# A change to a kernel

A Trainium2 kernel in raw Bass. Each change is traced through the code before it is run; then its result is given, and at the end why.

## The inputs

From the reference program:

~~~python
D_MODEL = 1024
BATCH = 1
SEQ = 512
DEPTH = 2
CHUNK = 64
ROPE_THETA = 10000.0
EPS = 1e-6
NEG = -1e30
N_BRANCH = 3
A_HEADS = 8
A_KV_HEADS = 2
A_HEAD_DIM = 64
A_WINDOW = 128
A_WIN_CHUNKS = A_WINDOW // CHUNK
A_WIDTH = A_HEADS * A_HEAD_DIM
A_KV_WIDTH = A_KV_HEADS * A_HEAD_DIM
B_HEADS = 4
B_KEY_DIM = 64
B_VAL_DIM = 128
B_GATE_RANK = 16
B_GATE_TAU = 16.0
B_KW = B_HEADS * B_KEY_DIM
B_WIDTH = B_HEADS * B_VAL_DIM
C_HEADS = 8
C_Q_RANK = 256
C_KV_RANK = 128
C_NOPE = 64
C_ROPE = 32
C_V = 64
C_WIDTH = C_HEADS * C_V
Q_BLOCK = 128
IN_SIZES = (
    A_WIDTH, A_KV_WIDTH, A_KV_WIDTH, A_WIDTH,
    B_KW, B_KW, B_WIDTH, B_GATE_RANK, B_WIDTH,
    C_Q_RANK, C_KV_RANK, C_ROPE, C_WIDTH,
    N_BRANCH * D_MODEL,
)
IN_WIDTH = sum(IN_SIZES)
kernel_name = "hybrid_swa_gla_mla_gated_merge"
_drawn_inputs = setup_inputs
def setup_inputs(seed: int = 0) -> dict:
    key = jax.random.key(seed)
    ks = jax.random.split(key, 18)
    f32 = jnp.float32
    def nrm(k, shape, scale):
        return jax.random.normal(k, shape, f32) * scale
    return {
        "x": nrm(ks[0], (BATCH, SEQ, D_MODEL), 1.0),
        "norm_g": 1.0 + nrm(ks[1], (DEPTH, D_MODEL), 0.02),
        "w_in": nrm(ks[2], (DEPTH, D_MODEL, IN_WIDTH), D_MODEL ** -0.5),
        "a_sinks": nrm(ks[3], (DEPTH, A_HEADS), 0.5),
        "w_oa": nrm(ks[4], (DEPTH, A_WIDTH, D_MODEL), A_WIDTH ** -0.5),
        "w_alpha": nrm(ks[5], (DEPTH, B_GATE_RANK, B_KW), B_GATE_RANK ** -0.5),
        "b_alpha": nrm(ks[6], (DEPTH, B_KW), 0.1),
        "b_head_g": 1.0 + nrm(ks[7], (DEPTH, B_VAL_DIM), 0.02),
        "w_ob": nrm(ks[8], (DEPTH, B_WIDTH, D_MODEL), B_WIDTH ** -0.5),
        "cq_g": 1.0 + nrm(ks[9], (DEPTH, C_Q_RANK), 0.02),
        "w_uq": nrm(ks[10], (DEPTH, C_Q_RANK, C_HEADS * (C_NOPE + C_ROPE)), C_Q_RANK ** -0.5),
        "ckv_g": 1.0 + nrm(ks[11], (DEPTH, C_KV_RANK), 0.02),
        "w_ukv": nrm(ks[12], (DEPTH, C_KV_RANK, C_HEADS * (C_NOPE + C_V)), C_KV_RANK ** -0.5),
        "w_oc": nrm(ks[13], (DEPTH, C_WIDTH, D_MODEL), C_WIDTH ** -0.5),
        "w_out": nrm(ks[14], (DEPTH, D_MODEL, D_MODEL), D_MODEL ** -0.5),
        "final_g": 1.0 + nrm(ks[15], (D_MODEL,), 0.02),
    }
def setup_inputs(seed=0):
    import zlib
    import numpy as np
    out = dict(_drawn_inputs(seed))
    spreads = {}
    factors = {'norm_g': 2.807,
     'a_sinks': 64.0,
     'b_alpha': 2.679,
     'b_head_g': 6.168,
     'cq_g': 8.0,
     'ckv_g': 8.0,
     'final_g': 8.214}
    for name, (base, spread) in spreads.items():
        noise = np.random.default_rng([zlib.crc32(name.encode()), seed]).standard_normal(out[name].shape)
        drawn = base * np.exp(spread * noise) if base else spread * noise
        out[name] = __import__('jax').numpy.asarray(drawn.astype(out[name].dtype))
    for name, factor in factors.items():
        out[name] = (out[name] * factor).astype(out[name].dtype)
    return out
~~~

## The kernel

This version passes the check below. Parts that the changes do not touch are left out, as marked.

~~~python
from contextlib import ExitStack
import numpy as np
import concourse.bass as bass
from concourse import mybir
F32 = mybir.dt.float32
F32R = mybir.dt.float32r
ALU = mybir.AluOpType
ACT = mybir.ActivationFunctionType
AX_X = mybir.AxisListType.X
DEPTH, D, S, CHUNK, P = 2, 1024, 512, 64, 128
EPS, NEG = 1e-6, -1e30
KT = D // P
TT = S // P
NC = S // CHUNK
A_HEADS, A_KV, A_DH = 8, 2, 64
GROUP = A_HEADS // A_KV
B_HEADS, B_DK, B_DV, B_RANK, B_TAU = 4, 64, 128, 16, 16.0
C_HEADS, C_QR, C_KVR, C_NOPE, C_ROPE, C_V = 8, 256, 128, 64, 32, 64
C_DH = C_NOPE + C_ROPE
A_SCALE, C_SCALE = A_DH ** -0.5, C_DH ** -0.5
BR = 512 // P
PX = 0
PC = [1, 2, 7]
PN1 = [3, 4, 5, 6]
PQA = [8, 9, 13, 14]
PQB = [10, 17]
PN2 = [11, 12, 15, 16]
PG = [18, 34, 53]
PM = [22, 38, 57]
PO = [30, 49, 65]
PUKV, PUQ = 46, 47
PW = 69
PIECES = 77
RAW = HL = 3
LATE = 2
TURN_PARTS, SP_PARTS, ACT_PARTS = 16, 8, 12
WARM = 6
def outputs_of(p):
    if p in PN1 or p in PN2:
        return 0
    if any(o <= p < o + 4 for o in PO):
        return 2
    return {PUKV: 8, PUQ: 3, PUQ + 1: 3}.get(p, 1)
def first_output(p):
    return sum(outputs_of(q) for q in range(p))
def act_reads(p, o):
    return (p == PUKV and o % 2 == 0) or (p, o) == (PUQ, 2) or p == PUQ + 1
def by_act(r):
    return sum(first_output(p) + o < r for p in (PUKV, PUQ, PUQ + 1) for o in range(outputs_of(p)) if act_reads(p, o))
def by_dve(r):
    return r - by_act(r)
def emptied_by(r):
    by_scalar = by_act(r + 1) > by_act(r)
    return not by_scalar, by_scalar
def signals_before(p):
    return sum(max(outputs_of(q), 1) for q in range(p))
def gate_index(p):
    for b in range(3):
        if PG[b] <= p < PG[b] + 4:
            return b, p - PG[b]
        if PM[b] <= p < PM[b] + 8:
            return b, 4 + p - PM[b]
    return None
C_SETS = (((1, 0, 0), (1, 1, 256)), ((0, 0, 0), (2, 0, 128)), ((0, 1, 0), (2, 1, 128)), ((3, 0, 0),), ((3, 1, 0),))
MIXED = (1, 2)
def make_schedule():
    todo = [("begin", 0)]
    def piece(*ps):
        for p in ps:
            for q in range(4):
                todo.append(("quarter", 4 * p + q))
    def half(p, n):
        todo.extend(("quarter", 4 * p + 2 * n + q) for q in range(2))
    def step(*names):
        for name, i in names:
            todo.append((name, i))
# ... lines 77 to 133 left out
    def quarters(n):
        for _ in range(min(n, len(fill))):
            q = fill.pop(0)
            todo.append(("quarter", q))
            g = gate_index(q // 4)
            if q % 4 == 3 and g is not None:
                b, j = g
                todo.append(("tanh", 12 * b + j))
                if 1 <= j < BR:
                    todo.append(("silu", BR * b + j - 1))
                if j == BR - 1:
                    todo.append(("silu", BR * b + j))
    fill = [4 * p + q for p in [*range(PO[0], PO[0] + 4), *range(PG[1], PG[1] + 12)] for q in range(4)]
    def spread(events):
        done = 0
        for at, *steps in events:
            quarters(at - done)
            done = at
            todo.extend(steps)
        quarters(len(fill))
# ... lines 154 to 209 left out
SCHEDULE = make_schedule()
def make_sends():
    ready = [("turn_a", 1), ("turn_a", 3)] + [("turn_c", y) for y in range(len(C_SETS))]
    behind = [("turn_a", 1), ("turn_a", 3), ("turn_c", 0), ("values_a", 0)] + [("value_c", y) for y in range(len(C_SETS) - 2)]
    sends = {}
    for n in range(len(ready)):
        at = max(SCHEDULE.index(ready[n]), SCHEDULE.index(behind[n]))
        quarter = [i for name, i in SCHEDULE[:at] if name == "quarter"][-1] + 1
        sends.setdefault(quarter // 4 + (2 if quarter % 4 < 2 else 3), []).append(n)
    return sends
SENDS = make_sends()
AUX = [s for s in SCHEDULE if s[0] in ("rms", "rstd_nat", "gla_end", "latent", "turn_ab")]
HEAD_ORDER = (0, 2, 1, 3)
G_X, G_BH, G_CQ, G_CKV, SINKS = 0, 8, 9, 11, 12
PARAMS = 20
IDENT, MEMBER = 0, 128
K_TABLE = 130
LATER = 130 + 2 * TT * C_ROPE // 2
CONSTS = LATER + P
class Signal:
    def __init__(self, ctx, nc, name, per_layer, before=0):
        self.sem = ctx.enter_context(nc.semaphore(name))
        self.per_layer, self.before = per_layer, before
    def at(self, layer, n):
        assert n > 0 or self.before > 0, "a wait on a register's value needs it above zero"
        return layer * self.per_layer + (self.before + max(n, 1 - self.before))
def build_hybrid_trunk(nc, x_t, pieces, params, alpha, tables, consts, final_g, out, k_rope_dram):
    with ExitStack() as ctx:
        def sb(name, shape, dt=F32):
            return ctx.enter_context(nc.sbuf_tensor(name, shape, dt))
        def sig(name, per_layer, before=0):
            return Signal(ctx, nc, name, per_layer, before)
        xt = sb("xt", [P, KT, S])
# ... lines 243 to 252 left out
        bank_a = sb("bank_a", [P, 6144])
# ... lines 254 to 257 left out
        work = sb("work", [P, 7, S])
        y_pre = sb("y_pre", [P, S])
        con = sb("con", [P, LATER])
# ... lines 261 to 265 left out
        rstd_nat = sb("rstd_nat", [P, TT])
        decay = sb("decay", [P, 2 * NC])
        neg_sink = sb("neg_sink", [P, A_HEADS])
        top = sb("top", [P, 2, A_HEADS])
        neg_top = sb("neg_top", [P, 2, A_HEADS])
        sink_exp = sb("sink_exp", [P, TT, A_HEADS])
        sums = sb("sums", [P, TT, A_HEADS])
        recip = sb("recip", [P, A_HEADS])
        ones, ident = ones_r[:, :].bitcast(F32), con[:, IDENT:IDENT + P]
        later, member = bank_a[:, 2048:2048 + P], con[:, MEMBER:MEMBER + 32]
        prob = [*(work[:, i, :] for i in range(3)), bank_a[:, 3072:3584]]
        blocks = work[:, 3:7, :].rearrange("p j (k h r) -> p j k h r", k=4, h=GROUP)
        turned = [bank_g[:, 0:2048], bank_g[:, 2048:4096], lat[:, 0:2048].bitcast(F32)]
        turned_a = [t.rearrange("p (c i k a r n) -> p c i k a r n", c=2, i=2, k=4, a=2, r=2) for t in turned]
        turned_o = turned[0].rearrange("p (i a r b q n) -> p a b i r q n", i=4, a=2, r=2, b=2, q=2)
        turned_c = [t.rearrange("p (i k h n) -> p i k h n", i=4, k=4, h=TT) for t in turned]
# ... lines 282 to 293 left out
        sq = [merged[:, 0, :], merged[:, 1, :]]
        sq_sum, ln_ms, ab1, k_rot = merged[:, 2, :], merged[:, 3, :], merged[:, 4, :], merged[0:C_ROPE, 5, :]
        lat_rstd = merged[:, 6, :]
        state = merged[:, 0:4, :].rearrange("p a (c j v) -> p (a c) j v", c=2, j=2)
        o_sq = [merged[:, 4 + b, :] for b in range(4)]
        warm = merged[:, 7, :]
        totals = work[:, 6, 0:256]
        o_nat = prob
        o_pre = [bank_a[:, 2048:2560], bank_a[:, 2560:3072]]
        head_ss, head_ln = sums[:, 0:2, :].rearrange("p a b -> p (a b)"), sums[:, 2:4, :].rearrange("p a b -> p (a b)")
        head_rs, head_tmp = sink_exp[:, 0:2, :].rearrange("p a b -> p (a b)"), sink_exp[:, 2:4, :].rearrange("p a b -> p (a b)")
        cos_r, sin_r = gates[:, 0, :], gates[:, 1, :]
        latent = gates[:, 2:5, :]
        k_ab = gates[:, 5, 0:TT * 48].rearrange("p (t n) -> p t n", t=TT)
        k_prod = gates[:, 5, TT * 48:TT * 112].rearrange("p (i t n) -> p i t n", i=4, t=TT)
        k_cos, k_sin = [con[:, K_TABLE + 64 * i:K_TABLE + 64 * i + 64].rearrange("p (t n) -> p t n", t=TT) for i in range(2)]
        dec = gates[:, 6:8, :].rearrange("p a (t n) -> p (a t) n", t=2)
        soft = gates[:, 8:10, :].rearrange("p a (t n) -> p (a t) n", t=2)
        log_a = gates[:, 10:12, :].rearrange("p a (t n) -> p (a t) n", t=2)
        log_hi, log_lo = (y[:, 0:2, :].rearrange("p a (t n) -> p (a t) n", t=2) for y in (y_hi, y_lo))
        ring = [ctx.enter_context(nc.psum_tensor(f"ring{i}", [P, S], F32)) for i in range(3)]
        quad = ctx.enter_context(nc.psum_tensor("nat", [P, 4, S], F32))
        nat = [quad[:, i, :] for i in range(4)]
        aux = ctx.enter_context(nc.psum_tensor("aux", [P, S], F32))
        o_bank = aux
        nat_gate = quad[:, :, 256:512]
        o_t = o_bank[:, :].rearrange("p (f n) -> p f n", f=BR)
        o_a = [o_t, *(nat[i].rearrange("p (f n) -> p f n", f=BR) for i in range(3))]
        def tokens_of(i, tile):
            if i - TT in MIXED:
                g = i - TT - MIXED[0]
                return tile[:, 2 * g:2 * g + 2, :].rearrange("p f (s r n) -> p s f r n", s=2, r=2)[:, :, :, 0, :]
            t = i if i < TT else C_SETS[i - TT if i == TT else n_sets - 1][0][0]
            return tile[:, 0:BR, t * P:(t + 1) * P]
        def pre_of(i):
            return y_pre[:, :].rearrange("p (s f n) -> p s f n", s=2, f=2) if i - TT in MIXED else \
                y_pre[:, :].rearrange("p (f n) -> p f n", f=BR)
# ... lines 331 to 333 left out
        HEADS = ((0, slice(0, 256)), (1, slice(0, 256)), (0, slice(256, 512)), (1, slice(256, 512)))
# ... lines 335 to 345 left out
        ACT_TILES = KT - LATE
# ... lines 347 to 350 left out
        aux_ready, aux_free = sig("aux_ready", len(AUX)), sig("aux_free", len(AUX), 1)
# ... lines 352 to 356 left out
        rope_out = sig("rope_out", 10)
        k_rope_saved, k_rope_placed = sig("k_rope_saved", 16), sig("k_rope_placed", 64)
        q_rope_placed = sig("q_rope_placed", 256)
        gla_soft = sig("gla_soft", 3)
        later_set, log_hi_set, log_lo_set = sig("later_set", 0), sig("log_hi_set", 1), sig("log_lo_set", 1)
        gate_in, gate_log, decay_in, dec_set = sig("gate_in", 1), sig("gate_log", 1), sig("decay_in", 1), sig("dec_set", 1)
        k_dec_set, v_a_set, v_b_set = sig("k_dec_set", TT), sig("v_a_set", TT), sig("v_b_set", TT)
        v_cleared, v_shifted = sig("v_cleared", 1), sig("v_shifted", 32)
        lat_sq, lat_acc, lat_rs = sig("lat_sq", 3), sig("lat_acc", 1), sig("lat_rs", 2)
        lat_norm, lat_hi_set, lat_lo_set = sig("lat_norm", 3), sig("lat_hi_set", 3), sig("lat_lo_set", 3)
        state_in, state_set = sig("state_in", 4), sig("state_set", 2 * NC)
        read_done, read_sq, head_sum = sig("read_done", 4), sig("read_sq", 4), sig("head_sum", 4)
        head_std, head_nat, head_blocks = sig("head_std", 1), sig("head_nat", 4), sig("head_blocks", 4)
# ... lines 370 to 379 left out
        POOL_PARTS = TURN_PARTS - ACT_PARTS
# ... lines 381 to 392 left out
        HALF = D // 2
# ... lines 394 to 401 left out
        NA = TT * A_KV
        LN_EXP, SQRT = "natural_log_exp_and_others", "sqrt_and_others"
        SETUP = 16 * 4
        block = ctx.enter_context(nc.Block())
        def place_blocks(engine, group, part, placed):
            i, j = divmod(part, 4)
            dst = turned[group if group < 2 else 2 - group % 2]
            engine.dma_start(dst[32 * j:32 * j + 32, S * i:S * i + S],
                             work[32 * i:32 * i + 32, 3 + j, :]).then_inc(placed.sem, 16)
        @block.sync
        def _(sp):
            for j in range(KT):
                sp.dma_start(xt[:, j, :], x_t[:, j, :]).then_inc(x_loaded[j].sem, 16)
                if j == 2:
                    for n in range(2, 4):
                        p, cols = HEADS[n]
                        sp.dma_start(raw[:, p, cols], pieces[p, :, cols]).then_inc(head_loaded[n].sem, 16)
                elif j in (3, 4):
                    sp.dma_start(raw[:, j - 3, 512:1024], pieces[j - 3, :, 512:1024]).then_inc(raw_loaded[j - 3].sem, 16)
# ... lines 421 to 427 left out
            for n in range(RAW + 1, DEPTH * PIECES):
# ... lines 429 to 451 left out
                for group in SENDS.get(p, ()):
                    sp.wait_ge(blocks_set.sem, blocks_set.at(layer, 4 * group + 4))
                    if group < 2:
                        sp.wait_ge(y_pre_set.sem, y_pre_set.at(layer, B_HEADS))
                    elif group > 2:
                        sp.wait_ge(value_done.sem, value_done.at(layer, TT + group - 3))
# ... lines 458 to 467 left out
                if layer == DEPTH - 1 and p == PW + 4:
                    sp.wait_ge(merge_lo.sem, merge_lo.at(layer, KT))
                    sp.dma_start(gain, final_g).then_inc(gain_loaded.sem, 16)
                sp.wait_ge(lo_split.sem, n - RAW + 1)
                sp.dma_start(raw[:, n % RAW, :], pieces[n]).then_inc(raw_loaded[n % RAW].sem, 16)
            for t in range(TT):
                sp.wait_ge(scaled_dve.sem, t + 1)
# ... lines 475 to 481 left out
        def _(pe):
            def project(layer, quarter):
# ... lines 484 to 502 left out
                for n in range(lo, hi):
                    o, k, kw = jobs[n]
                    if natural:
                        bank = nat[o]
                        start, stop = k == 0, k == KT - 1
                        if start:
                            if p in PN2:
                                pe.wait_ge(k_dec_set.sem, k_dec_set.at(layer, o + 1))
                                pe.wait_ge(v_a_set.sem, v_a_set.at(layer, o + 1))
                            elif o == 0:
                                pe.wait_ge(o_read.sem, o_read.at(layer, 0))
                        dst = bank[:, 0:width]
                        wv = slice(kw * width, (kw + 1) * width)
                        ops = [(act_hi[:, k, o * P:(o + 1) * P], whi[:, wv]),
                               (act_lo[:, k, o * P:(o + 1) * P], whi[:, wv]),
# ... lines 518 to 553 left out
                    elif p in PO and n == 0:
                        pe.wait_ge(y_lo_set.sem, y_lo_set.at(layer, BR * (PO.index(p) + 1)))
                    for i, (stationary, moving) in enumerate(ops):
                        mm = pe.matmul(dst, stationary, moving, start=start and i == 0, stop=stop and i == 2)
# ... lines 558 to 563 left out
                def row_tile(p, k, t, bank):
                    slot, ts = (layer * PIECES + p) % HL, slice(t * P, (t + 1) * P)
                    cols = slice(k % 2 * HALF, k % 2 * HALF + HALF)
                    pe.matmul(bank, act_hi[:, k, ts], w_hi[:, slot, cols], start=k == 0, stop=False)
                    pe.matmul(bank, act_lo[:, k, ts], w_hi[:, slot, cols], start=False, stop=False)
                    return pe.matmul(bank, act_hi[:, k, ts], w_lo[:, slot, cols], start=False, stop=k == KT - 1)
# ... lines 570 to 617 left out
            def aux_bank(layer, u):
                pe.wait_ge(aux_free.sem, aux_free.at(layer, u))
            def value_a(i, bank):
                for h in range(A_KV):
                    for c in range(2):
                        for r in range(2):
                            out_view = bank[r * 64:r * 64 + 64, 2 * h:2 * h + 2, c * 64:c * 64 + 64]
                            mm = pe.matmul(out_view.rearrange("p a (i n) -> p a i n", i=2),
                                           (v_as, v_a)[c][:, i, h * A_DH:(h + 1) * A_DH],
                                           turned_a[i // 2][:, c, :, 2 * (i % 2) + h, :, r, :].rearrange("p i a n -> p a i n"),
                                           start=True, stop=True)
                return mm
# ... lines 630 to 635 left out
            for layer in range(DEPTH):
                u = 0
                for name, i in SCHEDULE:
# ... lines 639 to 674 left out
                        pe.wait_ge(later_set.sem, 1)
                        pe.wait_ge(log_lo_set.sem, log_lo_set.at(layer, 1))
                        for t in range(TT):
                            pe.matmul(nat_gate[:, t, :], later_r[:, :], log_hi[:, t, :], start=True, stop=False)
                            mm = pe.matmul(nat_gate[:, t, :], later_r[:, :], log_lo[:, t, :], start=False, stop=True)
                        mm.then_inc(decay_in.sem, 1)
                    elif name == "gla_end":
                        aux_bank(layer, u)
                        if i == 0:
                            for t in range(TT):
                                mm = pe.matmul(aux[32 * t:32 * t + 32, 0:256], member, log_a[:, t, :], start=True, stop=True)
                        else:
                            for j in range(2):
                                mm = pe.transpose(aux[:, j * P:(j + 1) * P], totals[:, j * P:(j + 1) * P], ident)
                    elif name == "latent":
                        aux_bank(layer, u)
                        pe.wait_ge(lat_sq_lo.sem, lat_sq_lo.at(layer, i + 1))
                        pe.matmul(aux[:, :], ones_r[:, :], lat_hi[:, 2 * i, :], start=True, stop=False)
                        mm = pe.matmul(aux[:, :], ones_r[:, :], lat_lo[:, 2 * i, :], start=False, stop=True)
                    elif name == "gla_state":
# ... lines 695 to 705 left out
                    elif name == "gla_read":
                        pe.wait_ge(state_set.sem, state_set.at(layer, 2 * NC))
                        for t in range(TT):
                            for pair in range(2):
# ... lines 710 to 777 left out
        def _(act):
            def split_hi(layer, p):
                n = layer * PIECES + p
                act.wait_ge(raw_loaded[n % RAW].sem, 16 * (n // RAW + 1))
                act.wait_ge(proj_done.sem, proj_done.at(layer, signals_before(p - HL + 1) if p >= HL else p - HL + 1))
                nc.scalar.activation(w_hi[:, n % HL, :], raw[:, n % RAW, :], ACT.Copy).then_inc(hi_split.sem, 1)
            def rms_of(layer, u, place, dst, n, tmp):
                act.wait_ge(aux_ready.sem, aux_ready.at(layer, u + 1))
                nc.scalar.activation(tmp, aux[:, :], ACT.Ln, scale=1.0 / n, bias=eps[:, 0:1]).then_inc(log_set.sem, 1)
                act.wait_ge(log_set.sem, log_set.at(layer, place + 1))
                nc.scalar.activation(dst, tmp, ACT.Exp, scale=-0.5).then_inc(rough_set.sem, 1)
            def std_of(layer, u, dst, n):
                act.wait_ge(aux_ready.sem, aux_ready.at(layer, u + 1))
                nc.scalar.activation(dst, aux[:, :], ACT.Sqrt, scale=1.0 / n, bias=eps[:, 0:1]).then_inc(aux_free.sem, 1)
            def square(layer, n, buffer_used=True):
                if buffer_used:
                    act.wait_ge(x_acc.sem, x_acc.at(layer, n - 2))
                nc.scalar.activation(sq[n % 2], xt[:, (n - 1 - LATE) % KT, :], ACT.Square).then_inc(x_sq.sem, 1)
# ... lines 796 to 801 left out
            def split_x(layer, j):
                act.wait_ge(proj_free.sem, proj_free.at(layer, j + 1 - KT))
                if j < 6:
                    act.wait_ge(act_used.sem, act_used.at(layer, j // 2 - 2))
                elif j == 6:
                    act.wait_ge(proj_done.sem, proj_done.at(layer, 0))
                nc.scalar.activation(act_hi[:, j, :], xt[:, j, :], ACT.Copy,
                                     scale=par_all[:, layer, G_X + j:G_X + j + 1]).then_inc(x_hi.sem, 1)
            def head_hi_part(n):
                p, cols = HEADS[n]
                act.wait_ge(head_loaded[n].sem, 16)
                nc.scalar.activation(w_hi[:, p, cols], raw[:, p, cols], ACT.Copy).then_inc(head_hi.sem, 1)
# ... lines 814 to 829 left out
            for layer in range(DEPTH):
                u = 0
                for name, i in SCHEDULE:
# ... lines 833 to 837 left out
                    elif name == "quarter" and i % 4 == 3:
# ... lines 839 to 863 left out
                            act.wait_ge(aux_free.sem, aux_free.at(layer, AUX.index(("rstd_nat", 0)) + 1))
# ... lines 865 to 873 left out
                        if p >= PO[2] and p < PO[2] + 4:
                            for o in range(2):
                                j = 2 * (p - PO[2]) + o
                                act.wait_ge(merged_set.sem, merged_set.at(layer, KT + j + 1))
                                nc.scalar.activation(act_hi[:, j, :], merged[:, j, :], ACT.Copy,
                                                     scale=0.5).then_inc(merge_hi.sem, 1)
                        if layer + 1 < DEPTH and PW < p <= PW + KT - LATE:
                            act.wait_ge(proj_free.sem, proj_free.at(layer, by_dve(first_output(p))))
# ... lines 882 to 887 left out
                        if p == PQB[0]:
# ... lines 889 to 891 left out
                            act.dma_start(v_as[64:128, :, :], v_a[0:64, :, :]).then_inc(v_shifted.sem, 16)
                            act.wait_ge(aux_free.sem, aux_free.at(layer, AUX.index(("turn_ab", 0)) + 1))
                            act.dma_start(k_rope_dram, k_rot).then_inc(k_rope_saved.sem, 16)
                    elif name == "early":
                        act.wait_ge(x_acc.sem, x_acc.at(layer, LATE))
                        for n in range(2):
                            act.wait_ge(proj_free.sem, proj_free.at(layer, by_dve(first_output(PC[n]) + 1)))
                            nc.scalar.activation(sq[n], latent[:, n, :], ACT.Square).then_inc(lat_sq.sem, 1)
                    elif name == "turn_ab":
                        act.wait_ge(aux_ready.sem, aux_ready.at(layer, u + 1))
                        act.wait_ge(ones_row.sem, ones_row.at(layer, 1))
                        nc.scalar.activation(ab1[32:32 + B_RANK, :], aux[32:32 + B_RANK, :],
                                             ACT.Copy).then_inc(ab_turned.sem, 1)
                        nc.scalar.activation(k_rot, aux[0:C_ROPE, :], ACT.Copy).then_inc(aux_free.sem, 1)
                    elif name == "tanh":
                        b, j = divmod(i, 12)
# ... lines 908 to 911 left out
                    elif name == "sum_split":
                        act.wait_ge(x_acc.sem, x_acc.at(layer, LATE))
                        nc.scalar.activation(lat_hi[:, 1, :], sq_sum, ACT.Copy).then_inc(sum_hi.sem, 1)
                    elif name == "rms":
                        nc.scalar.preload_act_table_set(LN_EXP)
                        rms_of(layer, u, 0, rstd[:, :], D, ln_ms)
                    elif name == "gla_gate":
                        act.wait_ge(gate_in.sem, gate_in.at(layer, 1))
                        nc.scalar.activation(soft, nat_gate, ACT.Abs).then_inc(gla_soft.sem, 1)
                        act.wait_ge(gla_soft.sem, gla_soft.at(layer, 1))
                        nc.scalar.activation(soft, soft, ACT.Exp, scale=-1.0).then_inc(gla_soft.sem, 1)
                        act.wait_ge(gla_soft.sem, gla_soft.at(layer, 2))
                        nc.scalar.activation(soft, soft, ACT.Ln, bias=1.0).then_inc(gla_soft.sem, 1)
                        if layer == 0:
                            act.wait_ge(setup_loaded.sem, SETUP)
                            nc.scalar.activation(later_r[:, :], later, ACT.Copy).then_inc(later_set.sem, 1)
                        act.wait_ge(gate_log.sem, gate_log.at(layer, 1))
                        nc.scalar.activation(log_hi, log_a, ACT.Copy).then_inc(log_hi_set.sem, 1)
                    elif name == "gla_decay":
                        act.wait_ge(decay_in.sem, decay_in.at(layer, 1))
                        nc.scalar.activation(dec, nat_gate, ACT.Exp).then_inc(dec_set.sem, 1)
                    elif name == "gla_end":
                        act.wait_ge(aux_ready.sem, aux_ready.at(layer, u + 1))
                        if i == 0:
                            nc.scalar.activation(totals, aux[:, 0:256], ACT.Copy).then_inc(aux_free.sem, 1)
                        else:
                            for j in range(2):
                                one = nc.scalar.activation(decay[:, NC * j:NC * j + NC].rearrange("p (t c) -> p t c", t=TT),
                                                           aux[:, j * P:(j + 1) * P].rearrange("p (t m) -> p t m", t=TT)[:, :, 0:2],
                                                           ACT.Exp)
                            one.then_inc(aux_free.sem, 1)
                    elif name == "latent":
                        if i == 1:
                            act.wait_ge(lat_norm.sem, lat_norm.at(layer, 2))
                        rms_of(layer, u, 1 + i, lat_rstd, (C_QR, C_KVR)[i], ln_ms)
                    elif name == "latent_hi":
                        for n in ((0, 1), (2,))[i]:
                            act.wait_ge(lat_norm.sem, lat_norm.at(layer, n + 1))
                            nc.scalar.activation(lat_hi[:, n, :], latent[:, n, :], ACT.Copy).then_inc(lat_hi_set.sem, 1)
                    elif name == "gla_read":
                        act.wait_ge(read_done.sem, read_done.at(layer, 4))
# ... lines 953 to 955 left out
                    elif name == "gla_norm":
                        nc.scalar.preload_act_table_set(LN_EXP)
                        act.wait_ge(head_sum.sem, head_sum.at(layer, 4))
                        nc.scalar.activation(head_ln, head_ss, ACT.Ln, scale=1.0 / B_DV, bias=eps[:, 0:1]).then_inc(log_set.sem, 1)
                        act.wait_ge(log_set.sem, log_set.at(layer, 4))
                        nc.scalar.activation(head_rs, head_ln, ACT.Exp, scale=-0.5).then_inc(rough_set.sem, 1)
                    elif name == "gla_hi":
                        h = HEAD_ORDER[i]
                        act.wait_ge(y_pre_set.sem, y_pre_set.at(layer, i + 1))
                        nc.scalar.activation(y_hi[:, h, :], o_pre[i % 2], ACT.Copy).then_inc(y_hi_set.sem, 1)
                    elif name == "score_a":
                        for qt in (2 * i, 2 * i + 1):
# ... lines 968 to 971 left out
                            for g in range(A_KV):
                                k = 2 * (qt % 2) + g
                                for hh in range(GROUP):
                                    h = GROUP * g + hh
                                    one = nc.scalar.activation(prob[k][:, hh * P:(hh + 1) * P],
                                                               nat[k][:, hh * P:(hh + 1) * P], ACT.Exp, scale=A_SCALE,
                                                               bias=neg_top[:, qt % 2, h:h + 1],
                                                               accum_out=sums[:, qt, h:h + 1])
                                one.then_inc(exp_done.sem, 1)
                    elif name == "score_c":
                        for a in range(4):
# ... lines 983 to 985 left out
                            for n, (qt, g, col) in enumerate(C_SETS[i]):
                                keys = slice(col, col + (qt + 1) * P)
                                one = nc.scalar.activation(prob[a][:, keys], nat[a][:, keys], ACT.Exp, scale=C_SCALE,
                                                           bias=neg_top[:, i % 2, 4 * n + a:4 * n + a + 1],
                                                           accum_out=sums[:, qt, 4 * g + a:4 * g + a + 1])
                            one.then_inc(exp_done.sem, 1)
                    elif name == "gla_send":
                        act.wait_ge(head_blocks.sem, head_blocks.at(layer, 4))
# ... lines 994 to 1049 left out
        def _(dve):
            def add_square(layer, n):
                dve.wait_ge(x_sq.sem, x_sq.at(layer, n))
                add(layer, n)
            def add(layer, n):
                if n == LATE + 1:
                    nc.vector.tensor_copy(sq_sum, sq[n % 2]).then_inc(x_acc.sem, 1)
                else:
                    dve.wait_ge(x_acc.sem, x_acc.at(layer, n - 1))
                    nc.vector.tensor_tensor(sq_sum, sq_sum, sq[n % 2], ALU.add).then_inc(x_acc.sem, 1)
            def refine(layer, u, place, y, n):
                dve.wait_ge(rough_set.sem, rough_set.at(layer, place + 1))
                nc.vector.tensor_tensor(y_pre[:, :], y, y, ALU.mult).then_inc(newton.sem, 1)
                dve.wait_ge(newton.sem, newton.at(layer, 2 * place + 1))
                nc.vector.scalar_tensor_tensor(y_pre[:, :], aux[:, :], n * EPS, y_pre[:, :], ALU.add,
                                               ALU.mult).then_inc(aux_free.sem, 1)
                dve.wait_ge(aux_free.sem, aux_free.at(layer, u + 1))
                nc.vector.tensor_scalar(y_pre[:, :], y_pre[:, :], -0.5 / n, 1.5, ALU.mult,
                                        ALU.add).then_inc(newton.sem, 1)
                dve.wait_ge(newton.sem, newton.at(layer, 2 * place + 2))
                return nc.vector.tensor_tensor(y, y_pre[:, :], y, ALU.mult)
            def split_lo(layer, p):
                if p >= PIECES:
                    layer, p = layer + 1, p - PIECES
                if layer < DEPTH:
                    dve.wait_ge(hi_split.sem, hi_split.at(layer, p + 1))
                    n = layer * PIECES + p
                    nc.vector.tensor_tensor(w_lo[:, n % HL, :], raw[:, n % RAW, :], w_hi[:, n % HL, :].bitcast(F32),
                                            ALU.subtract).then_inc(lo_split.sem, 1)
            def evacuated(layer, p, n=1):
                dve.wait_ge(proj_done.sem, proj_done.at(layer, signals_before(p) + n))
            def gate_branch(layer, i):
                dve.wait_ge(silu_set.sem, silu_set.at(layer, BR * (2 + i // TT)))
                if i > 0:
                    dve.wait_ge(y_lo_set.sem, y_lo_set.at(layer, BR + i))
                out = o_a[i] if i < TT else o_t
                if i - TT in MIXED:
                    out = out.rearrange("p (s f) n -> p s f n", s=2)
                return nc.vector.tensor_tensor(pre_of(i), out, tokens_of(i, gates), ALU.mult)
# ... lines 1089 to 1093 left out
            def split_x(layer, j):
                dve.wait_ge(x_hi.sem, x_hi.at(layer, j + 1))
                nc.vector.scalar_tensor_tensor(act_lo[:, j, :], xt[:, j, :], par_all[:, layer, G_X + j:G_X + j + 1],
                                               act_hi[:, j, :].bitcast(F32), ALU.mult,
                                               ALU.subtract).then_inc(x_lo.sem, 1)
            def head_lo_half(p, cols):
                return nc.vector.tensor_tensor(w_lo[:, p, cols], raw[:, p, cols], w_hi[:, p, cols].bitcast(F32), ALU.subtract)
# ... lines 1101 to 1114 left out
            def add_first_rows():
                dve.wait_ge(rows_placed.sem, 16 * 16)
                for t in range(TT):
                    nc.vector.tensor_tensor(out_first[:, t, :], nat[t], x_rows[:, t, 0:HALF], ALU.add).then_inc(rows_added.sem, 1)
            def gain_first_rows():
                dve.wait_ge(gain_loaded.sem, 16)
                for t in range(TT):
                    dve.wait_ge(rows_sq.sem, t + 1)
                    nc.vector.tensor_tensor(out_first[:, t, :], out_first[:, t, :], gain[:, 0, :],
                                            ALU.mult).then_inc(rows_gained.sem, 1)
                nc.vector.tensor_scalar(row_bias, row_ss[:, :, 0], 1.0 / D, EPS, ALU.mult, ALU.add).then_inc(rows_bias.sem, 1)
# ... lines 1126 to 1139 left out
            for layer in range(DEPTH):
                u = 0
                for name, i in SCHEDULE:
# ... lines 1143 to 1185 left out
                    elif name == "k_dec":
                        dve.wait_ge(dec_set.sem, dec_set.at(layer, 1))
                        for t in range(TT):
                            dve.wait_ge(v_a_set.sem, v_a_set.at(layer, t + 1))
                            nc.vector.scalar_tensor_tensor(k_dec[:, t, :], nat[t][:, 0:256], rstd_nat[:, t:t + 1],
                                                           dec[:, t, :], ALU.mult, ALU.mult).then_inc(k_dec_set.sem, 1)
                    elif name == "rstd_nat":
                        dve.wait_ge(aux_ready.sem, aux_ready.at(layer, u + 1))
                        nc.vector.tensor_copy(rstd_nat[:, :], aux[:, :].rearrange("p (t n) -> p t n", t=TT)[:, :, 0]
                                              ).then_inc(aux_free.sem, 1)
                    elif name == "gla_gate":
                        for n, squares in enumerate((sq_sum, sq[0])):
# ... lines 1198 to 1203 left out
                    elif name == "log_lo":
                        dve.wait_ge(log_hi_set.sem, log_hi_set.at(layer, 1))
                        nc.vector.tensor_tensor(log_lo, log_a, log_hi.bitcast(F32), ALU.subtract).then_inc(log_lo_set.sem, 1)
                    elif name == "latent_norm":
                        refine(layer, AUX.index(("latent", i)), 1 + i, lat_rstd, (C_QR, C_KVR)[i]).then_inc(lat_rs.sem, 1)
                        dve.wait_ge(lat_rs.sem, lat_rs.at(layer, i + 1))
                        for n in ((0, 1), (2,))[i]:
# ... lines 1211 to 1214 left out
                        for n in ((0, 1), (2,))[i]:
                            dve.wait_ge(lat_hi_set.sem, lat_hi_set.at(layer, n + 1))
                            nc.vector.tensor_tensor(lat_lo[:, n, :], latent[:, n, :], lat_hi[:, n, :].bitcast(F32),
                                                    ALU.subtract).then_inc(lat_lo_set.sem, 1)
                    elif name == "gla_state":
                        dve.wait_ge(state_in.sem, state_in.at(layer, TT))
                        dve.wait_ge(aux_free.sem, aux_free.at(layer, AUX.index(("gla_end", 1)) + 1))
                        for c in range(NC):
                            for j in range(2):
                                col = c // 4 * 256 + j * P
                                new = nat[2 * (c // 2 % 2) + c % 2][:, col:col + P]
                                if c == 0:
                                    nc.vector.tensor_copy(state[:, 0, j, :], new).then_inc(state_set.sem, 1)
# ... lines 1228 to 1264 left out
                    elif name == "gla_out":
# ... lines 1266 to 1272 left out
                        for t in range(TT):
                            pre, gate = (x[:, t * P:t * P + P].rearrange("p (i n) -> p i n", i=4) for x in (o_pre[i % 2], gates[:, h, :]))
                            one = nc.vector.scalar_tensor_tensor(pre, turned_o[:, t // 2, t % 2, :, h % 2, h // 2, :],
                                                                 par_all[:, layer, G_BH:G_BH + 1], gate, ALU.mult, ALU.mult)
                        one.then_inc(y_pre_set.sem, 1)
                    elif name == "gla_lo":
                        h = HEAD_ORDER[i]
# ... lines 1280 to 1407 left out
                            dve.wait_ge(aux_free.sem, aux_free.at(layer, AUX.index(("rstd_nat", 0)) + 1))
# ... lines 1409 to 1490 left out
ROWS_ORDER = [P * j + 32 * b + c for b in range(4) for j in range(KT) for c in range(32)]
# ... lines 1492 to 1495 left out
    def put(layer, p, w, cols, tiles=None):
        w = w[:, cols].reshape(-1, P, len(cols))
        w = w if tiles is None else w[tiles]
        out[layer, p, :, :w.shape[0] * w.shape[2]] = w.transpose(1, 0, 2).reshape(P, -1)
# ... lines 1500 to 1537 left out
def rotary_tables():
    out = np.zeros((P, 4, S), np.float32)
    pos = np.arange(S, dtype=np.float32)
    for n, dim in enumerate((A_DH, C_ROPE)):
        inv = (10000.0 ** (-np.arange(0, dim, 2) / dim)).astype(np.float32)
        ang = (inv[:, None] * pos[None, :]).astype(np.float32)
        reps = P // len(inv)
        out[:, 2 * n] = np.tile(np.cos(ang), (reps, 1))
        out[:, 2 * n + 1] = np.tile(np.sin(ang), (reps, 1))
    return out
def constant_table():
    t = np.arange(P)
    same = t[:, None] // CHUNK == t[None, :] // CHUNK
    out = np.zeros((P, CONSTS), np.float32)
    out[:, IDENT:IDENT + P] = np.eye(P)
    out[:, LATER:LATER + P] = (same & (t[:, None] > t[None, :])) / B_TAU
    inv = (10000.0 ** (-np.arange(0, C_ROPE, 2) / C_ROPE)).astype(np.float32)
    ang = (np.arange(S, dtype=np.float32).reshape(TT, P).T[:, :, None] * inv).astype(np.float32)
    out[:, K_TABLE:K_TABLE + 64] = np.cos(ang).reshape(P, 64)
    out[:, K_TABLE + 64:K_TABLE + 128] = np.sin(ang).reshape(P, 64)
    out[:, MEMBER:MEMBER + 2] = (t[:, None] // CHUNK == np.arange(2)[None, :]) / B_TAU
    return out
def kernel(x, norm_g, w_in, a_sinks, w_oa, w_alpha, b_alpha, b_head_g, w_ob, cq_g, w_uq, ckv_g, w_ukv, w_oc, w_out,
           final_g):
    import concourse.bacc as bacc
    from concourse.bass_utils import run_bass_kernel_spmd
    (x, norm_g, w_in, a_sinks, w_oa, w_alpha, b_alpha, b_head_g, w_ob, cq_g, w_uq, ckv_g, w_ukv, w_oc, w_out,
     final_g) = (np.asarray(a) for a in (x, norm_g, w_in, a_sinks, w_oa, w_alpha, b_alpha, b_head_g, w_ob, cq_g, w_uq,
                                         ckv_g, w_ukv, w_oc, w_out, final_g))
    params = np.zeros((P, DEPTH, PARAMS), x.dtype)
    for l in range(DEPTH):
        params[:, l, G_X:G_X + KT] = norm_g[l].reshape(KT, P).T
        params[:, l, G_BH] = b_head_g[l]
        params[:, l, G_CQ:G_CQ + 2] = cq_g[l].reshape(2, P).T
        params[:, l, G_CKV] = ckv_g[l]
        params[:, l, SINKS:SINKS + A_HEADS] = a_sinks[l][None, :]
    rows = np.zeros((P, DEPTH, B_HEADS * B_DK), x.dtype)
    rows[32:32 + B_RANK] = w_alpha.transpose(1, 0, 2)
    rows[32 + B_RANK] = b_alpha
    arrays = {
        "x_t": np.ascontiguousarray(x[0].T.reshape(KT, P, S).transpose(1, 0, 2)),
        "pieces": pack_pieces(w_in, w_oa, w_ob, w_oc, w_uq, w_ukv, w_out),
        "params": params,
        "alpha": rows,
        "tables": rotary_tables(),
        "consts": constant_table(),
        "final_gain": np.ascontiguousarray(np.broadcast_to(final_g[ROWS_ORDER].reshape(2, D // 2), (P, 2, D // 2))),
    }
    nc = bacc.Bacc("TRN2", target_bir_lowering=False, num_devices=1, dynamic_dma_scratch_size=1024)
    aps = [nc.dram_tensor(name, a.shape, mybir.dt.from_np(a.dtype), kind="ExternalInput").ap()
           for name, a in arrays.items()]
    out = nc.dram_tensor("out", (TT, P, D), F32, kind="ExternalOutput").ap()
    k_rope_dram = nc.dram_tensor("k_rope_dram", (C_ROPE, S), F32, kind="Internal").ap()
    build_hybrid_trunk(nc, *aps, out, k_rope_dram)
    r = run_bass_kernel_spmd(nc, [arrays], core_ids=[0])
    got = r.results[0]["out"].reshape(S, 4, KT, 32)
    return np.ascontiguousarray(got.transpose(0, 2, 1, 3).reshape(S, D))[None]
~~~

## The check

Each version is built for the chip and then run in the instruction-level simulator with its race detector on. The run must end, and the outputs must be finite and agree with the reference within bounds. A version can fail by a data race, a semaphore race, a deadlock, NaN or inf, wrong values, a read of memory that it has not written, or a refusal by the build. The simulator fills memory that was never written with NaN and refuses most reads of bytes that still belong to an earlier tile. The race detector takes semaphore waits and drains, with what follows from them, as order. Queue order serves between TensorE's matmuls and transposes, except in the row-tile case below; on another engine it does not order a compute instruction's write after an earlier compute instruction's read, whatever the distance. It also counts as data races, when nothing orders them, two engines on one PSUM bank and 32-partition quadrant, reads included; two matmuls from different row tiles of one tiling mode into one bank and quadrant; and two Pool instructions in which different Q7 cores both read or both write the same 16 partitions, the cores being counted from each operand's start partition. A wait on an engine's compute instruction covers its earlier compute instructions. Most reads of SBUF or PSUM bytes last written under another tensor's name are refused, padding included.

## Change 1, to the kernel above

~~~diff
--- before.py
+++ after.py
@@ -218,11 +218,11 @@
         sends.setdefault(quarter // 4 + (2 if quarter % 4 < 2 else 3), []).append(n)
     return sends
 SENDS = make_sends()
-AUX = [s for s in SCHEDULE if s[0] in ("rms", "rstd_nat", "gla_end", "latent", "turn_ab")]
+AUX = [s for s in SCHEDULE if s[0] in ("rms", "rstd_nat", "latent", "turn_ab")]
 HEAD_ORDER = (0, 2, 1, 3)
 G_X, G_BH, G_CQ, G_CKV, SINKS = 0, 8, 9, 11, 12
 PARAMS = 20
-IDENT, MEMBER = 0, 128
+IDENT, KEEP = 0, 128
 K_TABLE = 130
 LATER = 130 + 2 * TT * C_ROPE // 2
 CONSTS = LATER + P
@@ -233,7 +233,7 @@
     def at(self, layer, n):
         assert n > 0 or self.before > 0, "a wait on a register's value needs it above zero"
         return layer * self.per_layer + (self.before + max(n, 1 - self.before))
-def build_hybrid_trunk(nc, x_t, pieces, params, alpha, tables, consts, final_g, out, k_rope_dram):
+def build_hybrid_trunk(nc, x_t, pieces, params, alpha, tables, consts, final_g, out, k_rope_dram, ends_dram):
     with ExitStack() as ctx:
         def sb(name, shape, dt=F32):
             return ctx.enter_context(nc.sbuf_tensor(name, shape, dt))
@@ -272,7 +272,7 @@
         sums = sb("sums", [P, TT, A_HEADS])
         recip = sb("recip", [P, A_HEADS])
         ones, ident = ones_r[:, :].bitcast(F32), con[:, IDENT:IDENT + P]
-        later, member = bank_a[:, 2048:2048 + P], con[:, MEMBER:MEMBER + 32]
+        later, keep = bank_a[:, 2048:2048 + P], con[:, KEEP:KEEP + 1]
         prob = [*(work[:, i, :] for i in range(3)), bank_a[:, 3072:3584]]
         blocks = work[:, 3:7, :].rearrange("p j (k h r) -> p j k h r", k=4, h=GROUP)
         turned = [bank_g[:, 0:2048], bank_g[:, 2048:4096], lat[:, 0:2048].bitcast(F32)]
@@ -297,7 +297,6 @@
         state = merged[:, 0:4, :].rearrange("p a (c j v) -> p (a c) j v", c=2, j=2)
         o_sq = [merged[:, 4 + b, :] for b in range(4)]
         warm = merged[:, 7, :]
-        totals = work[:, 6, 0:256]
         o_nat = prob
         o_pre = [bank_a[:, 2048:2560], bank_a[:, 2560:3072]]
         head_ss, head_ln = sums[:, 0:2, :].rearrange("p a b -> p (a b)"), sums[:, 2:4, :].rearrange("p a b -> p (a b)")
@@ -309,6 +308,7 @@
         k_cos, k_sin = [con[:, K_TABLE + 64 * i:K_TABLE + 64 * i + 64].rearrange("p (t n) -> p t n", t=TT) for i in range(2)]
         dec = gates[:, 6:8, :].rearrange("p a (t n) -> p (a t) n", t=2)
         soft = gates[:, 8:10, :].rearrange("p a (t n) -> p (a t) n", t=2)
+        ends = soft
         log_a = gates[:, 10:12, :].rearrange("p a (t n) -> p (a t) n", t=2)
         log_hi, log_lo = (y[:, 0:2, :].rearrange("p a (t n) -> p (a t) n", t=2) for y in (y_hi, y_lo))
         ring = [ctx.enter_context(nc.psum_tensor(f"ring{i}", [P, S], F32)) for i in range(3)]
@@ -360,6 +360,7 @@
         gla_soft = sig("gla_soft", 3)
         later_set, log_hi_set, log_lo_set = sig("later_set", 0), sig("log_hi_set", 1), sig("log_lo_set", 1)
         gate_in, gate_log, decay_in, dec_set = sig("gate_in", 1), sig("gate_log", 1), sig("decay_in", 1), sig("dec_set", 1)
+        ends_set, ends_saved, ends_placed = sig("ends_set", 1), sig("ends_saved", 32), sig("ends_placed", 32)
         k_dec_set, v_a_set, v_b_set = sig("k_dec_set", TT), sig("v_a_set", TT), sig("v_b_set", TT)
         v_cleared, v_shifted = sig("v_cleared", 1), sig("v_shifted", 32)
         lat_sq, lat_acc, lat_rs = sig("lat_sq", 3), sig("lat_acc", 1), sig("lat_rs", 2)
@@ -678,14 +679,6 @@
                             pe.matmul(nat_gate[:, t, :], later_r[:, :], log_hi[:, t, :], start=True, stop=False)
                             mm = pe.matmul(nat_gate[:, t, :], later_r[:, :], log_lo[:, t, :], start=False, stop=True)
                         mm.then_inc(decay_in.sem, 1)
-                    elif name == "gla_end":
-                        aux_bank(layer, u)
-                        if i == 0:
-                            for t in range(TT):
-                                mm = pe.matmul(aux[32 * t:32 * t + 32, 0:256], member, log_a[:, t, :], start=True, stop=True)
-                        else:
-                            for j in range(2):
-                                mm = pe.transpose(aux[:, j * P:(j + 1) * P], totals[:, j * P:(j + 1) * P], ident)
                     elif name == "latent":
                         aux_bank(layer, u)
                         pe.wait_ge(lat_sq_lo.sem, lat_sq_lo.at(layer, i + 1))
@@ -929,17 +922,18 @@
                         nc.scalar.activation(log_hi, log_a, ACT.Copy).then_inc(log_hi_set.sem, 1)
                     elif name == "gla_decay":
                         act.wait_ge(decay_in.sem, decay_in.at(layer, 1))
-                        nc.scalar.activation(dec, nat_gate, ACT.Exp).then_inc(dec_set.sem, 1)
+                        nc.scalar.activation(ends, nat_gate, ACT.Exp).then_inc(ends_set.sem, 1)
+                        nc.scalar.activation(dec, nat_gate, ACT.Exp, scale=keep).then_inc(dec_set.sem, 1)
                     elif name == "gla_end":
-                        act.wait_ge(aux_ready.sem, aux_ready.at(layer, u + 1))
                         if i == 0:
-                            nc.scalar.activation(totals, aux[:, 0:256], ACT.Copy).then_inc(aux_free.sem, 1)
+                            act.wait_ge(ends_set.sem, ends_set.at(layer, 1))
+                            for c in range(2):
+                                act.dma_start(ends_dram[:, c:c + 1, :].rearrange("t c n -> c t n"), ends[CHUNK * c + CHUNK - 1:CHUNK * c + CHUNK, :, :]).then_inc(ends_saved.sem, 16)
                         else:
+                            act.wait_ge(ends_saved.sem, ends_saved.at(layer, 32))
                             for j in range(2):
-                                one = nc.scalar.activation(decay[:, NC * j:NC * j + NC].rearrange("p (t c) -> p t c", t=TT),
-                                                           aux[:, j * P:(j + 1) * P].rearrange("p (t m) -> p t m", t=TT)[:, :, 0:2],
-                                                           ACT.Exp)
-                            one.then_inc(aux_free.sem, 1)
+                                act.dma_start(decay[:, NC * j:NC * j + NC],
+                                              ends_dram[:, :, j * P:(j + 1) * P].rearrange("t c p -> p (t c)"), allow_slow_non_contiguous=True).then_inc(ends_placed.sem, 16)
                     elif name == "latent":
                         if i == 1:
                             act.wait_ge(lat_norm.sem, lat_norm.at(layer, 2))
@@ -1218,7 +1212,7 @@
                                                     ALU.subtract).then_inc(lat_lo_set.sem, 1)
                     elif name == "gla_state":
                         dve.wait_ge(state_in.sem, state_in.at(layer, TT))
-                        dve.wait_ge(aux_free.sem, aux_free.at(layer, AUX.index(("gla_end", 1)) + 1))
+                        dve.wait_ge(ends_placed.sem, ends_placed.at(layer, 32))
                         for c in range(NC):
                             for j in range(2):
                                 col = c // 4 * 256 + j * P
@@ -1551,11 +1545,13 @@
     out = np.zeros((P, CONSTS), np.float32)
     out[:, IDENT:IDENT + P] = np.eye(P)
     out[:, LATER:LATER + P] = (same & (t[:, None] > t[None, :])) / B_TAU
+    for c in range(2):
+        out[t // CHUNK == c, LATER + CHUNK * c + CHUNK - 1] = 1 / B_TAU
     inv = (10000.0 ** (-np.arange(0, C_ROPE, 2) / C_ROPE)).astype(np.float32)
     ang = (np.arange(S, dtype=np.float32).reshape(TT, P).T[:, :, None] * inv).astype(np.float32)
     out[:, K_TABLE:K_TABLE + 64] = np.cos(ang).reshape(P, 64)
     out[:, K_TABLE + 64:K_TABLE + 128] = np.sin(ang).reshape(P, 64)
-    out[:, MEMBER:MEMBER + 2] = (t[:, None] // CHUNK == np.arange(2)[None, :]) / B_TAU
+    out[:, KEEP] = t % CHUNK != CHUNK - 1
     return out
 def kernel(x, norm_g, w_in, a_sinks, w_oa, w_alpha, b_alpha, b_head_g, w_ob, cq_g, w_uq, ckv_g, w_ukv, w_oc, w_out,
            final_g):
@@ -1588,7 +1584,8 @@
            for name, a in arrays.items()]
     out = nc.dram_tensor("out", (TT, P, D), F32, kind="ExternalOutput").ap()
     k_rope_dram = nc.dram_tensor("k_rope_dram", (C_ROPE, S), F32, kind="Internal").ap()
-    build_hybrid_trunk(nc, *aps, out, k_rope_dram)
+    ends_dram = nc.dram_tensor("ends_dram", (TT, 2, B_HEADS * B_DK), F32, kind="Internal").ap()
+    build_hybrid_trunk(nc, *aps, out, k_rope_dram, ends_dram)
     r = run_bass_kernel_spmd(nc, [arrays], core_ids=[0])
     got = r.results[0]["out"].reshape(S, 4, KT, 32)
     return np.ascontiguousarray(got.transpose(0, 2, 1, 3).reshape(S, D))[None]
~~~

### Trace

1. The diff, hunk by hunk.
- `AUX` loses both `gla_end` entries; `aux_ready` and `aux_free` get `per_layer` smaller by 2.
- `MEMBER` becomes `KEEP` (column 128 of `con`); `keep` is `[128, 1]`.
- New argument `ends_dram`, an Internal DRAM tensor `(4, 2, 256)`.
- `totals` (`work[:, 6, 0:256]`) goes; `ends = soft`, which is `gates[:, 8:10, :]` viewed `[128, 4, 256]`.
- New semaphores `ends_set` (1 per layer), `ends_saved` (32), `ends_placed` (32).
- PE: the `gla_end` block goes.
- ACT `gla_decay`: two Exp reads of `nat_gate`, into `ends` and into `dec` with `scale=keep`.
- ACT `gla_end`: two DMAs `ends` to `ends_dram`, then two DMAs `ends_dram` to `decay`.
- DVE `gla_state` waits on `ends_placed` instead of `aux_free`.
- Host: columns 63 and 127 of `later` are refilled; `KEEP` column written.

2. Values. `later[k, m]` is `1/16` for k > m in the same chunk, so `nat_gate[m]` sums `log_a` over later tokens. Column 63 was all zero; it now holds `1/16` for k in 0..63, column 127 for k in 64..127. Partitions 63 and 127 therefore hold the chunk totals that `member` gave before. `keep` is 0 on those two partitions, so `dec` is exp(0) = 1 there, as before, and the scale is 1 elsewhere. The totals are finite sums, so no 0 times inf arises.

3. Layout. Old: `aux[32t + c, n]` transposed, columns `[:, :, 0:2]` to `decay[:, 8j + 2t + c]`. New: c = 0 copies `ends[63:64]` to `ends_dram[:, 0, :]`, c = 1 copies `ends[127:128]` to `ends_dram[:, 1, :]`, both `[1, 4, 256]`. For j = 1, `decay[p, 8 + 2t + c] = ends_dram[t, c, 128 + p]`. Strides are t 512 and c 256, so `(t c)` merges into step 256, count 8. The order agrees.

4. Operand legality. Every DMA is fp32 to fp32, SBUF or DRAM only, issued from ACT. The gather has 128 × 8 single-element runs over 16 engines, 64 each, far under the 65,535 limit. Both `ends_dram` halves are fully written before the gather reads them. `keep` is an fp32 SBUF pointer operand; in layer 0 ACT passes `act.wait_ge(setup_loaded.sem, SETUP)` in `gla_gate`, which precedes `gla_decay` through `log_hi_set`, `log_lo_set`, `decay_in`. The load of `con` itself is left out.

5. New semaphore counts. `ends_set.at(0, 1)` = 1, `at(1, 1)` = 2. `ends_saved`: two increments of 16, waits at 32 and 64. `ends_placed`: waits at 32 and 64. Each wait is the full sum of both DMAs, so no partial count meets it. Layer 1's stores into `ends_dram` follow layer 0's gather, since DVE waited `ends_placed` at 32 and layer 1's `gate_log` comes later on DVE.

6. Does `ends` overwrite `soft` before its reader ends? `soft` is written by the three `gla_gate` activations and consumed by DVE to form `log_a` (left out). The chain is `gate_log`, ACT `log_hi` copy, `log_hi_set`, DVE `log_lo`, `log_lo_set`, PE matmuls, `decay_in`. A wait on a DVE compute instruction covers its earlier compute ones, so `act.wait_ge(decay_in.sem, ...)` orders the write of `ends` after those reads.

7. PSUM. Both Exp reads of `nat_gate` are on ACT. DVE's `k_dec` reads `nat[t][:, 0:256]` in the same four banks after `dec_set`, which rides on the second activation and covers the first. No two engines meet on a bank there.

8. Is the DMA read of `ends` ordered before `gates[:, 8:10]` is rewritten? The `tanh` step has `b, j = divmod(i, 12)` with j up to 11, matching twelve `gates` slots; its destination is left out. ACT waits `ends_saved` at 32 in `gla_end` 1, so any ACT write after that step is ordered, and DVE is ordered after `ends_placed`. Of ACT's writes, only one placed between `gla_end` 0 and 1 would race. Slots 0 to 7 hold `cos_r`, `latent`, `k_ab` and `dec`. The schedule is left out, and no printed line shows such a write.

9. Does the gather overwrite `decay` while layer 0's `gla_state` still reads it? Layer 1's ACT waits `gate_log.at(1, 1)`, a later DVE instruction, before `gla_decay` and `gla_end`. That wait covers layer 0's reads.

10. Waits removed with the PE block: `aux_bank(layer, u)` twice, and ACT's `aux_ready` wait. What did they order?
- PE's `gla_end` 0 waited for the previous aux user to free the bank. The next aux step now waits `aux_free.at(layer, u)` with u smaller by 2, which is that same previous user's count. The bank stays guarded.
- After `gla_end` 1, later PE work was known to follow the earlier aux frees and ACT's `totals` copy, which covers earlier ACT instructions such as the `dec` Exp. PE's PN2 overwrite of `nat[o]` waits `k_dec_set.at(layer, o + 1)`, which follows `dec_set`. The `nat_gate` reads are thereby finished first.
- DVE's `gla_state` wait covered ACT up to `gla_end` 1. `state` aliases `merged[:, 0:4]` (`sq`, `sq_sum`, `ln_ms`), which ACT touches in `sum_split`, `early` and `rms_of`. The new wait is on a DMA that ACT issues, and a DMA's completion does not show that earlier ACT activations completed. Printed covers remain: `k_dec` waits `dec_set`, and `refine` waits `rough_set`, which follows the Exp that reads `ln_ms`. Whether `latent_norm` precedes `gla_state` is in the schedule, which is left out.

11. Does `u` still count correctly? Each engine sets `u = 0` per layer; the lines that advance `u` and increment `aux_ready` are left out. The removed PE block left `mm` without `then_inc`, as the `latent` block does, so a shared tail increments `aux_ready`. The printed waits use `AUX.index(...)` and `len(AUX)`, both of which follow the edited list; the only printed index of `gla_end` was in `gla_state` and is replaced. The printed lines show one `aux_free` increment per remaining step (`refine`, `rstd_nat`, `turn_ab`), and ACT's two `gla_end` increments leave along with the two entries.

12. Weighing. Values, layout, counts and bank use agree. No printed line gives a certain fault. Possible faults, in rank: a race on `merged[:, 0:4]` or `gates[:, 8:10]` through lost order (steps 8, 10), then an aux count mismatch in unprinted lines (step 11). The riskiest new access is the DMA read of `ends`; `act.wait_ge(ends_set.sem, ends_set.at(layer, 1))` closes it on the front and `act.wait_ge(ends_saved.sem, ends_saved.at(layer, 32))` on the back. The version is expected to pass.

Verdict before the run: it passes the check (chance of passing: 62 in 100).

### Result

The version passed the check. It also gave the right result on a Trainium2 chip.

## Why change 1 passed

A near version failed with a data race:

~~~text
PsumBankConflict: PSUM bank conflict (core 0): DVE READ(nat) and the earlier Activation READ(nat) both use PSUM bank 3, partitions 0-31, and nothing orders them: the earlier instruction is Activation instruction #56 and engine DVE is only synchronized with Activation instructions through #55.
Prior Instruction I-5714 : ACT Activation out=[dt.float32@gates_set+4096:[[6144, 128], [1, 1024]]] in=[dt.float32@nat_set+256:[[2048, 128], [512, 4], [1, 256]], 0, 1, 0] func=ActivationFunctionType.Exp  update:S[ends_set]++1
[cut]
~~~

From that version to this one:

~~~diff
--- before.py
+++ after.py
@@ -510,5 +510,4 @@
                             if p in PN2:
                                 pe.wait_ge(k_dec_set.sem, k_dec_set.at(layer, o + 1))
-                                pe.wait_ge(ends_set.sem, ends_set.at(layer, 1))
                                 pe.wait_ge(v_a_set.sem, v_a_set.at(layer, o + 1))
                             elif o == 0:
@@ -924,6 +923,6 @@
                     elif name == "gla_decay":
                         act.wait_ge(decay_in.sem, decay_in.at(layer, 1))
+                        nc.scalar.activation(ends, nat_gate, ACT.Exp).then_inc(ends_set.sem, 1)
                         nc.scalar.activation(dec, nat_gate, ACT.Exp, scale=keep).then_inc(dec_set.sem, 1)
-                        nc.scalar.activation(ends, nat_gate, ACT.Exp).then_inc(ends_set.sem, 1)
                     elif name == "gla_end":
                         if i == 0:
~~~

The weak point is the second ACT read of `nat_gate`. `nat_gate` is `quad[:, :, 256:512]`, so each Exp in `gla_decay` touches all four banks of `nat`. DVE's `k_dec` reads `nat[t][:, 0:256]` in those banks after `dve.wait_ge(dec_set.sem, dec_set.at(layer, 1))`. The columns are disjoint, but the check's rule, which the message applies, counts two engines on one bank and quadrant as a race, reads included. The Trainium skill's page "PSUM — Partial Sum Buffer" states the same for a ScalarE read against a VectorE read at disjoint columns.

Here the `ends` Exp is issued first and `dec_set` rides on the `dec` Exp after it. By the check's rule a wait on a compute instruction covers that engine's earlier compute instructions, so the one DVE wait clears both reads.

The near version had the two lines swapped. Its message names the `ends` Exp (`update:S[ends_set]++1`, Activation instruction #56) and says DVE is synchronized only through #55, likely the `dec` Exp. The DVE reader is cut from the message; it is likely `k_dec`. The near version's `pe.wait_ge(ends_set.sem, ends_set.at(layer, 1))` guarded only PE's overwrite of `nat[o]`, not DVE. With the order reversed that wait is unneeded, since `k_dec_set` follows `dec_set`.

The trace in hindsight. Step 7 decided it: `dec_set` rides on the second Exp and covers the first, which is the order the near version lacked. Step 10 missed an order when it said that the DMA's completion shows nothing of earlier ACT activations: ACT waits `ends_set` before it issues the stores and `ends_saved` before the gather, so DVE's wait on `ends_placed` covers ACT through the `ends` Exp. Steps 4, 8, 10 and 11 rested on left-out lines: the `con` load, the `tanh` destination, the schedule order of `latent_norm` and `gla_state`, and the tail that advances `u`. Step 8 left open when slots 8 and 9 are written. The pass settles the doubts ranked in step 12 for this schedule: no race on `merged[:, 0:4]` or `gates[:, 8:10]`, and no aux count mismatch. Step 12 named the DMA read of `ends` as the riskiest access; the near version's fault lay at the bank reads of step 7.

To carry over. When a second ScalarE read of a PSUM tensor is added beside one whose semaphore a VectorE reader of the same bank waits on, check that the awaited increment sits on the last of those reads. Disjoint columns do not help, and a wait added for TensorE does not by itself order VectorE.
